# A change to a kernel

A Trainium2 kernel in raw Bass. Each change is traced through the code before it is run; then its result is given, and at the end why.

## The inputs

From the reference program:

~~~python
D_MODEL = 1024
BATCH = 1
SEQ = 256
DEPTH = 2
CHUNK = 64
N_MIXERS = 3
ALPHA = (2.0 * DEPTH) ** 0.25
BETA = (8.0 * DEPTH) ** -0.25
LN_EPS = 1e-5
RMS_EPS = 1e-6
SC_WIDTH = 3
MLA_HEADS = 8
QK_NOPE = 128
QK_ROPE = 64
V_HEAD = 128
Q_LORA = 3 * D_MODEL // 8
KV_LORA = D_MODEL // 4
ROPE_THETA = 10000.0
Q_BLOCK = 128
CONF_WIDTH = 31
D_FF = 4 * D_MODEL
N_A = len(range(0, DEPTH, N_MIXERS))
N_B = len(range(1, DEPTH, N_MIXERS))
N_C = len(range(2, DEPTH, N_MIXERS))
DEPTH_2 = 1
LEFT_CHUNKS = 8
BAND = LEFT_CHUNKS + 1
EPS = 1e-5
D_FF_2 = 2816
SSD_HEADS = 16
SSD_HEAD_DIM = 64
SSD_INNER = SSD_HEADS * SSD_HEAD_DIM
SSD_GROUPS = 2
SSD_STATE = 128
CONV_WIDTH = 4
CONV_DIM = SSD_INNER + 2 * SSD_GROUPS * SSD_STATE
ATT_HEADS = 8
ATT_HEAD_DIM = 64
ATT_INNER = ATT_HEADS * ATT_HEAD_DIM
MAX_REL = 256
MIX_WIDTH = SSD_INNER + ATT_INNER
PROJ_DIM = SSD_INNER + CONV_DIM + SSD_HEADS + 3 * ATT_INNER
_drawn_inputs = setup_inputs
def setup_inputs(seed=0):
    out = dict(first_inputs(seed))
    for name, value in second_inputs(seed + 1).items():
        if name != "x":
            out[name + "_2"] = value
    return out
def setup_inputs(seed=0):
    import zlib
    import numpy as np
    out = dict(_drawn_inputs(seed))
    spreads = {}
    factors = {'mla_g_q': 8.0,
     'mla_g_kv': 8.0,
     'ffn1_norm_2': 5.394,
     'mix_norm_2': 2.936,
     'conv_b_2': 15.315,
     'ssd_norm_2': 27.529,
     'rel_bias_2': 26.563,
     'ffn2_norm_2': 23.028,
     'final_norm_2': 22.773,
     'd_skip_2': 46.108}
    for name, (base, spread) in spreads.items():
        noise = np.random.default_rng([zlib.crc32(name.encode()), seed]).standard_normal(out[name].shape)
        drawn = base * np.exp(spread * noise) if base else spread * noise
        out[name] = __import__('jax').numpy.asarray(drawn.astype(out[name].dtype))
    for name, factor in factors.items():
        out[name] = (out[name] * factor).astype(out[name].dtype)
    return out
~~~

## The kernel

This version passes the check below. Parts that the changes do not touch are left out, as marked.

~~~python
from contextlib import ExitStack
import numpy as np
import concourse.bass as bass
from concourse import mybir
F32 = mybir.dt.float32
F32R = mybir.dt.float32r
BF16 = mybir.dt.bfloat16
ACT = mybir.ActivationFunctionType
ALU = mybir.AluOpType
AX_X = mybir.AxisListType.X
P = 128
TOKENS = 256
TILES = TOKENS // P
D = 1024
KD = D // P
HALF = 512
CHUNK_F = 256
CT = CHUNK_F // P
RING = 4
SLAB = 2048
# ... lines 21 to 45 left out
ROW_SC, ROW_XBC, ROW_XBC_B = 0, SC_TAPS * KD, SC_TAPS * KD + XBC_TAPS * XT
# ... lines 47 to 49 left out
def shape_constants():
    c = np.zeros((P, C_ALL), np.float32)
# ... lines 52 to 64 left out
def two_blocks(nc, t, consts, out):
    FF_CHUNKS = D_FF // CHUNK_F
    SG_CHUNKS = D_FF_2 // CHUNK_F
    SC_CHUNKS = D // CHUNK_F
    N_SC = 4 * SC_CHUNKS
    N_FF = 2 * FF_CHUNKS
    N_MLA = 4 + 4 + 2 + 4
    N_SG = 3 * SG_CHUNKS
# ... lines 73 to 78 stand in the diff
    S_HY = S_SG[0] + N_SG
    N_SLABS = S_SG[1] + N_SG
    width = [SLAB] * N_SLABS
    loads = [1] * N_SLABS
    for s in S_SG:
        loads[s] = loads[s + 1] = 2
    DQ, KV, UQ, UK, UV, WO = S_MLA, S_MLA + 2, S_MLA + 4, S_MLA + 8, S_MLA + 9, S_MLA + 10
# ... lines 86 to 95 left out
    VDT_K = (range(0, 3), range(3, 6), range(6, KD))
# ... lines 97 to 102 left out
    with ExitStack() as ctx:
# ... lines 104 to 107 left out
        raw = sb("raw", [P, RING, SLAB])
        weight_hi = sb("weight_hi", [P, RING, SLAB], F32R)
        weight_lo = sb("weight_lo", [P, RING, SLAB], F32R)
        x_tok = sb("x_tok", [P, TILES, D])
        normed = sb("normed", [P, TILES, D])
        x_parts = sb("x_parts", [P, KD, 2, TOKENS], F32R)
        xh, xl = x_parts[:, :, 0, :], x_parts[:, :, 1, :]
# ... lines 115 to 120 left out
        gain = sb("gain", [P, D])
        bias = sb("bias", [P, D])
        gain2 = sb("gain2", [P, D])
# ... lines 124 to 126 left out
        zeros = sb("zeros", [P, HALF], BF16)
# ... lines 128 to 137 left out
        acc = ctx.enter_context(nc.psum_tensor("acc", [P, 4, HALF], F32))
        up_banks = ctx.enter_context(nc.psum_tensor("up", [P, 4, HALF], F32))
        up = [up_banks[:, i, :] for i in range(4)]
        ident = cst[:, C_ID:C_ID + P]
        tri = cst[:, C_TRI:C_TRI + P]
        after = cst[:, C_AFTER:C_AFTER + P]
# ... lines 144 to 171 left out
        xdt = take(TILES * D, TILES, D)
        xdt_end = take(D)
# ... lines 174 to 189 left out
        first_landed, first_hi, first_lo = sem("first_landed"), sem("first_hi"), sem("first_lo")
        x_landed = [sem(f"x_landed{i}") for i in range(TILES)]
        landed = [sem(f"landed{i}") for i in range(RING)]
        hi_done, lo_done, slab_used = sem("hi_done"), sem("lo_done"), sem("slab_used")
# ... lines 194 to 203 left out
        turned, operand_high, operand_low, acc_part, seeded = (
            sem("turned"), sem("operand_high"), sem("operand_low"), sem("acc_part"), sem("seeded"))
        fresh = Sems("fresh", "sum act hidden turned hi")
        sc = Sems("sc", "c_copied ch_made conv0 y_made y_hi chunk")
        mlp = Sems("mlp", "small_out summed squared hidden_hi chunk")
        glu = Sems("glu", "small_out summed gate hidden hidden_hi chunk")
# ... lines 210 to 214 left out
        def up_view(w):
            return w.rearrange("(k p) n -> p k n", p=P)
        def up_chunks(w):
            return w.rearrange("(k p) (c f) -> p k c f", p=P, f=CHUNK_F)
        def down_chunks(w):
            return w.rearrange("(c j p) n -> p c j n", p=P, j=CT)
        def spread(v, n):
# ... lines 222 to 227 stand in the diff
            return up_banks[:, b:b + CT, TOKENS:HALF]
        def pair(a):
            return a.rearrange("p (f n) -> p f n", f=CT)
        def heads(a, n=8):
            return a.rearrange("p (h d) -> p h d", h=n)
        def per_head(a, n=8):
            return a.unsqueeze(2).to_broadcast([P, n, SSD_HD])
# ... lines 235 to 242 left out
        def _(sp):
            def load(m, dst, src):
                sp.dma_start(dst, src).then_inc(landed[m % RING], 16)
            def place_free(m):
                if m >= RING:
                    sp.wait_ge(lo_done, m - RING + 1)
            sp.dma_start(cst[:, 0:C_TRI], consts[:, 0:C_TRI]).then_inc(ident_landed, 16)
            for tile in range(TILES):
                sp.dma_start(x_tok[:, tile, :], t["x"][0, tile * P:(tile + 1) * P, :]).then_inc(x_landed[tile], 16)
# ... lines 252 to 271 stand in the diff
                first = up_view(t["ff_w1"][i])
                s = S_FF[i]
                for j in range(2):
                    place_free(s + j)
                    load(s + j, raw3(s + j, 4, HALF), first[:, 4 * j:4 * j + 4, 0:HALF])
                place_free(s + 2)
                load(s + 2, raw3(s + 2, KD, CHUNK_F), w1[:, :, 2, :])
                with sp.Fori(0, MLP_PASSES) as it:
                    for j in range(4):
                        sp.wait_ge(lo_done, 4 * it + (s + 3 + j - RING + 1))
                        chunk = 2 * it + (0, 3, 1, 4)[j]
                        slot = (s + 3 + j) % RING
                        if j % 2:
                            sp.dma_start(raw3(slot, KD, CHUNK_F), w1[:, :, bass.ds(chunk, 1), :])\
                              .then_inc(landed[slot], 16)
                        else:
                            sp.dma_start(raw3(slot, CT, D), w2[:, bass.ds(chunk, 1), :, :])\
                              .then_inc(landed[slot], 16)
                e = s + N_FF - 5
                for j, c in enumerate((4, 1, 3, 2, 1)):
                    place_free(e + j)
                    if j == 1:
                        load(e + j, raw3(e + j, KD, CHUNK_F), w1[:, :, FF_CHUNKS - c, :])
                    else:
                        load(e + j, raw3(e + j, CT, D), w2[:, FF_CHUNKS - c, :, :])
            def glu_weights(i):
# ... lines 298 to 301 left out
                for j in range(2):
                    place_free(s + j)
                    dst = raw3(s + j, 4, HALF)
                    for a, w in enumerate((wg, wu)):
                        load(s + j, dst[:, :, a * CHUNK_F:(a + 1) * CHUNK_F], w[:, 4 * j:4 * j + 4, 0, :])
                place_free(s + 2)
                load(s + 2, raw3(s + 2, KD, CHUNK_F), wg[:, :, 1, :])
                with sp.Fori(0, GLU_PASSES) as it:
                    for j in range(12):
                        sp.wait_ge(lo_done, 12 * it + (s + 3 + j - RING + 1))
                        slot = (s + 3 + j) % RING
                        c = 4 * it + j // 3
                        if j % 3 == 1:
                            sp.dma_start(raw3(slot, CT, D), wd[:, bass.ds(c, 1), :, :]).then_inc(landed[slot], 16)
                        else:
                            sp.dma_start(raw3(slot, KD, CHUNK_F), (wu, wg)[j % 3 // 2][:, :, bass.ds(c + 1 + j % 3 // 2, 1), :])\
                              .then_inc(landed[slot], 16)
                e = s + N_SG - 6
                for j, (w, c) in enumerate(((wu, 2), (wd, 3), (wg, 1), (wu, 1), (wd, 2), (wd, 1))):
                    place_free(e + j)
                    dst = raw3(e + j, CT, D) if w is wd else raw3(e + j, KD, CHUNK_F)
                    load(e + j, dst, w[:, SG_CHUNKS - c, :, :] if w is wd else w[:, :, SG_CHUNKS - c, :])
            mlp_weights(0)
            w = up_view(t["mla_w_dq"][0])
            for j in range(2):
                place_free(DQ + j)
                load(DQ + j, raw3(DQ + j, 4, Q_LORA), w[:, 4 * j:4 * j + 4, :])
            w = up_view(t["mla_w_dkv"][0])
            for j in range(2):
                place_free(KV + j)
                dst = raw3(KV + j, 4, KV_COLS)
                load(KV + j, dst[:, :, 0:KV_LORA + ROPE], w[:, 4 * j:4 * j + 4, :])
                load(KV + j, dst[:, :, KV_LORA + ROPE:], w[:, 4 * j:4 * j + 4, KV_LORA:])
            w = up_view(t["mla_w_uq"][0]).rearrange("p k (h c) -> p k h c", h=HEADS)
            for j in range(4):
                place_free(UQ + j)
                dst = raw3(UQ + j, KQ, UQ_COLS)
                for h in range(2):
                    load(UQ + j, dst[:, :, h * NOPE:(h + 1) * NOPE], w[:, :, 2 * j + h, 0:NOPE])
                    r0 = 2 * NOPE + h * ROPE
                    load(UQ + j, dst[:, :, r0:r0 + ROPE], w[:, :, 2 * j + h, NOPE:])
            for m, name in ((UK, "mla_w_uk"), (UV, "mla_w_uv")):
                place_free(m)
                load(m, raw3(m, KKV, D), t[name][0].rearrange("(k p) h d -> p k (h d)", p=P))
            w = down_chunks(t["mla_w_o"][0])
            for j in range(4):
                place_free(WO + j)
                load(WO + j, raw3(WO + j, CT, D), w[:, j, :, :])
# ... lines 350 to 352 left out
            for j, ks in enumerate(VDT_K):
                place_free(HV + j)
                dst = raw3(HV + j, len(ks), VDT)
                load(HV + j, dst[:, :, 0:ATT_INNER], w[:, ks[0]:ks[-1] + 1, V0:V0 + ATT_INNER])
                load(HV + j, dst[:, :, ATT_INNER:], w[:, ks[0]:ks[-1] + 1, DT0:DT0 + SSD_HEADS])
            for s, f0, n in ((HX, XBC0, 6), (HQK, Q0, 4), (HZ, Z0, 4)):
                for j in range(n):
                    place_free(s + j)
                    load(s + j, raw3(s + j, KD, CHUNK_F), w[:, :, f0 + j * CHUNK_F:f0 + (j + 1) * CHUNK_F])
            w = down_chunks(t["w_out_2"][0])
            for j in range(6):
                place_free(HWO + j)
                load(HWO + j, raw3(HWO + j, CT, D), w[:, (4, 5, 0, 1, 2, 3)[j], :, :])
            glu_weights(1)
            for n in range(2 * TILES):
                tile, c = n // 2, slice(n % 2 * HALF, (n % 2 + 1) * HALF)
                sp.wait_ge(norm[7]["tok"], n + 1)
                sp.dma_start(out[0, tile * P:(tile + 1) * P, c], normed[:, tile, c]).then_inc(out_landed, 16)
            sp.wait_ge(out_landed, 32 * TILES)
        @block.gpsimd
        def _(pool):
# ... lines 374 to 378 left out
            nc.gpsimd.memset(zeros[:, :], 0.0).then_inc(zeros_ready, 1)
# ... lines 380 to 427 left out
            norm_rows(5, (gain[:, :], t["mix_norm_2"][0], D))
            pool.dma_start(gain2[:, :], spread(t["ssd_norm_2"][0], D)).then_inc(hy["rows"], 16)
# ... lines 430 to 434 left out
            norm_rows(6, (gain[:, :], t["ffn2_norm_2"][0], D))
# ... lines 436 to 464 left out
            norm_rows(7, (gain[:, :], t["final_norm_2"], D))
            rms_root(7, 4.0 * RMS_EPS)
        @block.scalar
        def _(act):
# ... lines 469 to 473 left out
            def copy(dst, src, **kw):
                return nc.scalar.activation(dst, src, ACT.Copy, **kw)
            def round_slab(m):
                if m >= N_SLABS:
                    return
                act.wait_ge(landed[m % RING], landed_at[m])
                if m >= RING:
                    act.wait_ge(slab_used, m - RING + 1)
                copy(weight_hi[:, m % RING, 0:width[m]], raw[:, m % RING, 0:width[m]]).then_inc(hi_done, 1)
            def round_slab_at(m, off):
                act.wait_ge(landed[m % RING], off * (16 // RING) + landed_at[m])
                act.wait_ge(slab_used, off + (m - RING + 1))
                copy(weight_hi[:, m % RING, 0:width[m]], raw[:, m % RING, 0:width[m]]).then_inc(hi_done, 1)
            def operand_hi(b, between=()):
                for g in range(4):
                    tile, h = g // 2, g % 2
                    act.wait_ge(turned, 4 * b + g + 1)
                    copy(xh[:, 4 * h:4 * h + 4, tile * P:(tile + 1) * P],
                         up[g][:, :].rearrange("p (k n) -> p k n", k=4)).then_inc(operand_high, 1)
                    if g == 1:
                        for m in between:
                            round_slab(m)
            def seed(n, src_ready, factor):
                tile, h = n // 2, n % 2
                act.wait_ge(*src_ready)
                copy(acc[:, n, :], x_tok[:, tile, h * HALF:(h + 1) * HALF], scale=factor).then_inc(seeded, 1)
            def acc_squares(b, last, keep):
                for n in range(2 * TILES):
# ... lines 502 to 504 left out
                    else:
                        act.wait_ge(slab_used, last + 1)
                    nc.scalar.activation(normed[:, tile, h * HALF:(h + 1) * HALF], acc[:, n, :], ACT.Square,
                                         scale=float(D) ** -0.5, accum_out=mean_sq[:, tile, h:h + 1])\
                        .then_inc(norm[b]["squares"], 1)
                    if keep and h:
                        for m in (n - 1, n):
                            copy(x_tok[:, tile, (m % 2) * HALF:(m % 2 + 1) * HALF], acc[:, m, :], scale=0.5)\
                                .then_inc(norm[b]["resid"], 1)
            def mean_squares(b):
                for n in range(2 * TILES):
                    tile, h = n // 2, n % 2
                    c = slice(h * HALF, (h + 1) * HALF)
                    act.wait_ge(norm[b]["resid"], n + 1)
                    nc.scalar.activation(normed[:, tile, c], x_tok[:, tile, c], ACT.Square, scale=float(D) ** -0.5,
# ... lines 520 to 532 stand in the diff
                    if c == 1:
                        for n in range(2 * TILES):
                            seed(n, (x_landed[n // 2], 16), ALPHA)
                    if c:
                        act.wait_ge(sc["ch_made"], c)
                    copy(tmp_a[:, :], up[1][:, :]).then_inc(sc["c_copied"], 1)
                    round_slab(m + 1 + RING)
                    if c == 0:
                        act.wait_ge(cols_turned, 1)
                        copy(cols[:, :], up[3][:, 0:ROWS]).then_inc(cols_ready, 1)
                        act.wait_ge(cols_ready, 1)
                    act.wait_ge(sc["ch_made"], c + 1)
                    if c:
                        act.wait_ge(sc["y_made"], c)
                    for f in range(CT):
                        tap = cols[:, ROW_SC + (SC_TAPS - 1) * KD + CT * c + f:][:, 0:1]
# ... lines 549 to 563 stand in the diff
                        act.wait_ge(fresh["sum"], n + 1)
                    else:
                        act.wait_ge(slab_used, s + 2)
                    nc.scalar.activation((tmp_a, tmp_b)[tile][:, 0:k * P], acc[:, tile, 0:k * P], func)\
                        .then_inc(fresh["act"], 1)
                    round_slab(s + 3 + tile)
                    if tile == 0:
                        seed(2, src_ready, factor)
                        seed(3, src_ready, factor)
                for tile in range(TILES):
                    act.wait_ge(fresh["turned"], TILES * n + tile + 1)
                    copy(hh[:, 0:k, tile * P:(tile + 1) * P], up[2 + tile][:, 0:k * P].rearrange("p (f n) -> p f n", f=k))\
# ... lines 576 to 578 left out
                round_slab(s + 5)
            def mlp_part(i, b):
                s, q, before = S_FF[i], mlp, i * (FF_CHUNKS - 2)
                def small_out(par):
                    copy(pair(tmp_a[:, :]), small_part(2 * par)).then_inc(q["small_out"], 1)
                def hidden_hi(par):
                    copy(hh[:, CT * par:CT * par + CT, :], pair(tmp_c[:, :])).then_inc(q["hidden_hi"], 1)
                first_chunks(i, s, 4, ACT.Relu, (norm[b]["tok"], 2 * TILES), ALPHA)
                act.wait_ge(slab_used, s + 3)
                small_out(0)
                round_slab(s + 6)
                with act.Fori(0, MLP_PASSES) as it:
                    for j in range(4):
# ... lines 592 to 597 left out
                        else:
                            act.wait_ge(slab_used, 4 * it + (n + 1))
# ... lines 600 to 603 left out
                round_slab(n + RING)
                act.wait_ge(q["squared"], before + FF_CHUNKS - 3)
                hidden_hi(0)
                act.wait_ge(slab_used, n + 2)
                act.wait_ge(q["summed"], before + FF_CHUNKS - 3)
                small_out(1)
                round_slab(n + 1 + RING)
                act.wait_ge(slab_used, n + 3)
                act.wait_ge(q["squared"], before + FF_CHUNKS - 2)
                hidden_hi(1)
                round_slab(n + 2 + RING)
            def glu_part(i, b):
                s, q, before = S_SG[i], glu, i * (SG_CHUNKS - 1)
                def small_out(dst, b):
                    copy(pair(dst[:, :]), small_part(b)).then_inc(q["small_out"], 1)
                def gate():
                    nc.scalar.activation(tmp_c[:, :], tmp_a[:, :], ACT.Silu).then_inc(q["gate"], 1)
                def hidden_hi(par):
                    copy(hh[:, CT * par:CT * par + CT, :], pair(tmp_d[:, :])).then_inc(q["hidden_hi"], 1)
                first_chunks(2 + i, s, CT, ACT.Silu, (norm[b]["resid"], 2 * TILES), 2.0)
                act.wait_ge(slab_used, s + 3)
                small_out(tmp_a, 0)
                round_slab(s + 6)
                act.wait_ge(q["summed"], 2 * before + 1)
                gate()
                def chunk(off, c, j, rounded):
                    n = s + 3 + j
                    act.wait_ge(slab_used, off + (n + 1))
                    small_out(tmp_b, 2)
                    rounded(n + RING)
                    act.wait_ge(q["hidden"], c + (before + 1))
                    hidden_hi((c_par(j) + 1) % 2)
                    rounded(n + 1 + RING)
                def next_gate(off, c, j, rounded):
                    n = s + 3 + j
                    act.wait_ge(slab_used, off + (n + 3))
# ... lines 640 to 645 left out
                with act.Fori(0, GLU_PASSES) as it:
                    for j in range(0, 12, 3):
                        rounded = lambda m: round_slab_at(m, 12 * it)
                        chunk(12 * it, 4 * it + j // 3, j, rounded)
                        next_gate(12 * it, 4 * it + j // 3, j, rounded)
                c, j = SG_CHUNKS - 3, 12 * GLU_PASSES
                chunk(0, c, j, round_slab)
                next_gate(0, c, j, round_slab)
                n = s + N_SG - 3
                act.wait_ge(slab_used, n + 1)
                small_out(tmp_b, 2)
                round_slab(n + RING)
                act.wait_ge(q["hidden"], before + SG_CHUNKS - 1)
# ... lines 659 to 662 left out
            act.wait_ge(slab_used, DQ + 2)
# ... lines 664 to 680 left out
            act.wait_ge(slab_used, KV + 2)
            copy(pe_raw[:, 0, :], up[0][:, 0:TOKENS]).then_inc(mla["pe"], 1)
# ... lines 683 to 685 left out
            for j in range(4):
                act.wait_ge(slab_used, UQ + j + 1)
                if j:
                    act.wait_ge(mla["rotated"], j)
                copy(pe_raw[:, (j + 1) % 2, :], up[2 + j % 2][:, 0:TOKENS]).then_inc(mla["pe"], 1)
# ... lines 691 to 694 left out
            for j in range(4):
                if j < 3:
                    act.wait_ge(mla["k_ps"], j + 1)
                else:
                    act.wait_ge(slab_used, UK + 1)
# ... lines 700 to 703 left out
            act.wait_ge(slab_used, UV + 1)
            copy(v_a[:, 0, :].rearrange("p (h n) -> p h n", h=2), acc[:, 0:2, :]).then_inc(mla["v0"], 1)
            def attention(i, scale, prob, s_tile, t_bank, o_hi, o_tiles, lag):
                q = att[i]
                def step(h):
# ... lines 709 to 719 left out
                    if 1 <= h <= HEADS:
# ... lines 721 to 724 left out
                        copy(prob_t[:, g % 2, :], t_bank[:, 0:384]).then_inc(q["t_out"], 1)
                    if h >= lag:
# ... lines 727 to 729 left out
                        copy(o_hi(dst), src).then_inc(q["o_hi"], 1)
# ... lines 731 to 748 left out
            for tile in range(TILES):
                act.wait_ge(slab_used, HV + 3)
                copy(v_b[:, tile, 0:VDT // 2], acc[:, 2 * tile, 0:VDT // 2]).then_inc(hy["v_out"], 1)
# ... lines 752 to 763 left out
            for j in range(6):
                act.wait_ge(slab_used, HX + j + 1)
# ... lines 766 to 778 left out
            def keys_queries(j):
                act.wait_ge(slab_used, HQK + j + 1)
# ... lines 781 to 788 left out
            for g in range(4):
                act.wait_ge(hy["xs_ps"], g + 1)
                copy(y_tok[:, g // 2, g % 2 * HALF:(g % 2 + 1) * HALF], acc[:, g, :]).then_inc(hy["xs_out"], 1)
            keys_queries(1)
            for g in range(SSD_GROUPS):
                act.wait_ge(hy["cb_ps"], g + 1)
                copy(cb_off[:, g, :], up[g][:, P:2 * P]).then_inc(hy["cb_act"], 1)
# ... lines 796 to 799 left out
            for p in range(4):
# ... lines 801 to 810 left out
                act.wait_ge(slab_used, HZ + p + 1)
# ... lines 812 to 819 left out
            round_slab(HZ + 3 + RING)
            for tile in range(TILES):
                act.wait_ge(hy["y_gated"], 1 + tile)
                nc.scalar.activation(z_gate[tile][:, :], y_tok[:, tile, :], ACT.Square, scale=float(D) ** -0.5,
                                     accum_out=sumsq[:, 2 + tile:3 + tile]).then_inc(hy["sumsq"], 1)
            round_slab(HWO + RING)
            for g in range(4):
                act.wait_ge(hy["y_ps_t"], g + 1)
                copy(xh[:, 4 * (g % 2):4 * (g % 2) + 4, (g // 2) * P:(g // 2 + 1) * P],
                     up[g][:, :].rearrange("p (k n) -> p k n", k=4)).then_inc(hy["y_hi"], 1)
            for j in (1, 2, 3):
                round_slab(HWO + j + RING)
# ... lines 832 to 836 left out
        def _(dve):
# ... lines 838 to 843 left out
            def rest(dst, whole, high):
                return vec.tensor_tensor(dst, whole, high.bitcast(F32), ALU.subtract)
            def split_slab(m):
                if m >= N_SLABS:
                    return
                dve.wait_ge(hi_done, m + 1)
                w = width[m]
                rest(weight_lo[:, m % RING, 0:w], raw[:, m % RING, 0:w], weight_hi[:, m % RING, 0:w])\
                    .then_inc(lo_done, 1)
            def split_slab_at(m, off):
                dve.wait_ge(hi_done, off + (m + 1))
                w = width[m]
                rest(weight_lo[:, m % RING, 0:w], raw[:, m % RING, 0:w], weight_hi[:, m % RING, 0:w])\
                    .then_inc(lo_done, 1)
            def halves(a):
                return a.rearrange("p (h n) -> p h n", h=2)
            def operand_lo(b, tiles=range(TILES)):
                for tile in tiles:
                    for h in range(2):
                        g = 2 * tile + h
                        dve.wait_ge(operand_high, 4 * b + g + 1)
                        rest(xl[:, 4 * h:4 * h + 4, tile * P:(tile + 1) * P],
                             up[g][:, :].rearrange("p (k n) -> p k n", k=4),
                             xh[:, 4 * h:4 * h + 4, tile * P:(tile + 1) * P]).then_inc(operand_low, 1)
            def product_done(b, tile, h, last):
# ... lines 869 to 872 left out
                else:
                    dve.wait_ge(slab_used, last + 1)
            HALVES = (slice(0, HALF), slice(HALF, D))
# ... lines 876 to 903 left out
            def rms_norm(b, row, roots_before, rows_landed, tiles=range(TILES), of_acc=False):
                for tile in tiles:
                    dve.wait_ge(norm[b]["rstd"], roots_before + tile + 1)
                    dve.wait_ge(norm[b]["rows"], rows_landed)
                    if b == 5:
                        dve.wait_ge(norm[b]["resid"], 2 * tile + 2)
                    for h, c in enumerate(HALVES):
                        src = acc[:, 2 * tile + h, :] if of_acc else x_tok[:, tile, c]
                        vec.scalar_tensor_tensor(normed[:, tile, c], src, rstd[:, 2 + tile:3 + tile],
# ... lines 913 to 921 stand in the diff
            for c in range(SC_CHUNKS):
                split_slab(m + RING)
                split_slab(m + 1 + RING)
                dve.wait_ge(slab_used, m + 3)
                dve.wait_ge(sc["c_copied"], c + 1)
                vec.tensor_tensor(tmp_b[:, :], up[2][:, :], tmp_a[:, :], ALU.mult).then_inc(sc["ch_made"], 1)
                if c == 0:
                    dve.wait_ge(cols_ready, 1)
                dve.wait_ge(sc["conv0"], CT * (c + 1))
                for back in (1, 2):
                    for f in range(CT):
                        o = f * TOKENS
                        row = ROW_SC + (SC_TAPS - 1 - back) * KD + CT * c + f
                        ins = vec.scalar_tensor_tensor(
                            tmp_c[:, o + back:o + TOKENS], tmp_b[:, o:o + TOKENS - back], cols[:, row:row + 1],
                            tmp_c[:, o + back:o + TOKENS], ALU.mult, ALU.add)
# ... lines 938 to 952 stand in the diff
                return rest(hl[:, CT * par:CT * par + CT, :], pair(whole[:, :]), hh[:, CT * par:CT * par + CT, :])
            def first_chunks(n, s, k, both, ready):
                split_slab(s + 2)
                for tile in range(TILES):
                    dve.wait_ge(fresh["act"], TILES * n + tile + 1)
                    a = (tmp_a, tmp_b)[tile][:, 0:k * P]
                    b = acc[:, tile, k * P:2 * k * P] if both else a
                    vec.tensor_tensor((tmp_c, tmp_d)[tile][:, 0:k * P], a, b, ALU.mult).then_inc(fresh["hidden"], 1)
                    split_slab(s + 3 + tile)
                for tile in range(TILES):
                    dve.wait_ge(fresh["hi"], TILES * n + tile + 1)
                    rest(hl[:, 0:k, tile * P:(tile + 1) * P], up[2 + tile][:, 0:k * P].rearrange("p (f n) -> p f n", f=k),
                         hh[:, 0:k, tile * P:(tile + 1) * P]).then_inc(ready, 1)
                split_slab(s + 5)
            def mlp_part(i):
# ... lines 968 to 974 left out
                first_chunks(i, s, 4, False, q["chunk"])
# ... lines 976 to 978 left out
                with dve.Fori(0, MLP_PASSES) as it:
                    for j in range(4):
                        n = s + 3 + j
                        par = j // 2
                        if j % 2 == 0:
                            dve.wait_ge(q["hidden_hi"], 2 * it + (before + 1 + par))
                            hidden_lo(par, tmp_c).then_inc(q["chunk"], 1)
# ... lines 986 to 991 left out
                hidden_lo(0, tmp_c).then_inc(q["chunk"], 1)
# ... lines 993 to 997 left out
                hidden_lo(1, tmp_c).then_inc(q["chunk"], 1)
                split_slab(n + 2 + RING)
            def glu_part(i):
# ... lines 1001 to 1004 left out
                def gated(c):
                    dve.wait_ge(q["gate"], c)
                    dve.wait_ge(q["summed"], 2 * c)
                    vec.tensor_tensor(tmp_d[:, :], tmp_b[:, :], tmp_c[:, :], ALU.mult).then_inc(q["hidden"], 1)
                first_chunks(2 + i, s, CT, True, q["chunk"])
                summed(2 * before + 1, 0, tmp_a)
                split_slab(s + 6)
                def chunk(c, j, split):
# ... lines 1013 to 1018 left out
                    hidden_lo(par, tmp_d).then_inc(q["chunk"], 1)
# ... lines 1020 to 1024 left out
                with dve.Fori(0, GLU_PASSES) as it:
                    for j in range(0, 12, 3):
                        split = lambda m: split_slab_at(m, 12 * it)
                        chunk(4 * it + j // 3, j, split)
                        next_gate(4 * it + j // 3, j, split)
                c, j = SG_CHUNKS - 3, 12 * GLU_PASSES
                chunk(c, j, split_slab)
                next_gate(c, j, split_slab)
                chunk(c + 1, j + 3, split_slab)
# ... lines 1034 to 1057 left out
            for g, (k, n) in enumerate(((0, 2), (2, 1), (3, 2))):
                dve.wait_ge(mla["t_hi"], g + 1)
                rest(xl[:, k:k + n, :], up[1 + g][:, 0:n * TOKENS].rearrange("p (k n) -> p k n", k=n),
                     xh[:, k:k + n, :]).then_inc(mla["t_lo"], 1)
# ... lines 1062 to 1070 left out
            dve.wait_ge(slab_used, UV + 1)
# ... lines 1072 to 1084 left out
            def attention(i, scale, prob, s_bank, row_max, o_part, o_lo, o_hi, lag, late=False):
                q = att[i]
                def step(h, between=None):
# ... lines 1088 to 1101 left out
                    for g in range(max(h - lag - (late and h == HEADS), 0), h - lag + (not late or h != HEADS - 1)):
                        dve.wait_ge(q["o_hi"], g + 1)
                        dst, src = o_part(g)
                        rest(o_lo(dst), src, o_hi(dst)).then_inc(q["o_lo"], 1)
# ... lines 1106 to 1126 left out
            dve.wait_ge(slab_used, HV + 3)
# ... lines 1128 to 1252 left out
            for g in range(4):
                tile, f = g // 2, g % 2
                dve.wait_ge(hy["y_hi"], g + 1)
                rest(xl[:, 4 * f:4 * f + 4, tile * P:(tile + 1) * P], up[g][:, :].rearrange("p (k n) -> p k n", k=4),
                     xh[:, 4 * f:4 * f + 4, tile * P:(tile + 1) * P]).then_inc(hy["y_lo"], 1)
# ... lines 1258 to 1265 left out
        def _(pe):
            mm = nc.tensor.matmul
            def weights(m, off=0):
                pe.wait_ge(lo_done, off + (m + 1))
            def up_block(dst, m, col, step, k_tiles, x_tile=0, w_tile=0, first=True, last=True):
                for k in range(k_tiles):
                    c = (w_tile + k) * step + col
                    w_h = weight_hi[:, m % RING, c:c + P]
                    w_l = weight_lo[:, m % RING, c:c + P]
                    mm(dst, w_h, xh[:, x_tile + k, :], start=first and k == 0, stop=False)
# ... lines 1276 to 1301 stand in the diff
                    if f and between:
                        between()
                    bank = up[b + f]
                    w_h, w_l = [[w[:, m % RING, k * CHUNK_F + f * P:k * CHUNK_F + f * P + P] for k in range(KD)]
                                for w in (weight_hi, weight_lo)]
                    for k in range(KD):
                        mm(bank.rearrange("p (a n) -> p a n", a=2), w_h[k], x_parts[:, k, :, :], start=k == 0,
                           stop=k == KD - 1, skip_group_check=True)
                    for k in range(KD):
                        ins = mm(bank[:, 0:TOKENS], w_l[k], xh[:, k, :], start=False, stop=k == KD - 1,
                                 skip_group_check=True)
                ins.then_inc(slab_used, 1)
            def token_block(dst, s_h, s_l, w_h, w_l, first, last):
                open_group = dict(skip_group_check=True)
                for d, h, l in zip(dst, w_h, w_l):
                    mm(d, s_h, h, start=first, stop=False, **open_group)
                    mm(d, s_h, l, start=False, stop=False, **open_group)
                for d, h in zip(dst, w_h):
                    ins = mm(d, s_l, h, start=False, stop=last, **open_group)
                return ins
            def down_block(m, s_h, s_l, j, tile, halves, first, last):
                cut = slice(tile * P, (tile + 1) * P)
                c = [slice(j * D + h * HALF, j * D + (h + 1) * HALF) for h in halves]
                return token_block([acc[:, 2 * tile + h, :] for h in halves], s_h(j)[:, cut], s_l(j)[:, cut],
                                   [weight_hi[:, m % RING, x] for x in c], [weight_lo[:, m % RING, x] for x in c],
                                   first, last)
            def down_product(m, s_h, s_l, k_tiles, between=None):
                for j in range(k_tiles):
                    if j and between:
                        between()
                    for tile in range(TILES):
                        ins = down_block(m, s_h, s_l, j, tile, (0, 1), False, False)
                ins.then_inc(slab_used, 1)
            def last_products(b, k_tiles, slabs):
                for tile, halves in ((0, (0, 1)), (1, (0,)), (1, (1,))):
                    for n, (m, s_h, s_l, ready) in enumerate(slabs):
                        if tile == 0:
                            weights(m)
# ... lines 1340 to 1342 left out
                        if tile and halves == (1,):
                            ins.then_inc(slab_used, 1)
                    if halves != (1,):
                        ins.then_inc(acc_part, 1)
            def hidden(par, j0=0):
                return (lambda j: hh[:, CT * par + j0 + j, :]), (lambda j: hl[:, CT * par + j0 + j, :])
            def keep_warm(n):
                for _ in range(n):
                    mm(up[3][:, :], zeros[:, 0:P], zeros[:, :], start=True, stop=True)
            def turn_tile(b, src, tile):
                if b == 0:
                    pe.wait_ge(x_landed[tile], 16)
                for h in range(2):
                    if b:
                        pe.wait_ge(norm[b]["tok"], 2 * tile + h + 1)
                    for j in range(4):
                        f = (4 * h + j) * P
# ... lines 1360 to 1395 stand in the diff
            def fresh_product(b, m, k_tiles, dst, n, tile, middle=lambda: None):
                open_group = dict(skip_group_check=True)
                cut = slice(tile * P, (tile + 1) * P)
                def pieces(j, f):
                    at = (f - k_tiles[j][0]) * n * len(dst)
                    return [(d, slice(at + i * n, at + (i + 1) * n)) for i, d in enumerate(dst)]
                for j, ks in enumerate(k_tiles):
                    weights(m + j)
                    for f in ks:
                        if f % 4 == 0:
                            pe.wait_ge(operand_high, 4 * b + 2 * tile + f // 4 + 1)
                        for d, c in pieces(j, f):
                            mm(d, xh[:, f, cut], weight_hi[:, (m + j) % RING, c], start=f == 0, stop=False, **open_group)
                            mm(d, xh[:, f, cut], weight_lo[:, (m + j) % RING, c], start=False, stop=False, **open_group)
                middle()
                for j, ks in enumerate(k_tiles):
                    for f in ks:
                        if f % 4 == 0:
                            pe.wait_ge(operand_low, 4 * b + 2 * tile + f // 4 + 1)
                        for d, c in pieces(j, f):
                            ins = mm(d, xl[:, f, cut], weight_hi[:, (m + j) % RING, c], start=False, stop=f == KD - 1,
                                     **open_group)
                    if tile:
                        ins.then_inc(slab_used, 1)
                return ins
            BY_FOUR = (range(0, 4), range(4, KD))
            def first_chunks(n, b, src, s, k, ready):
# ... lines 1423 to 1426 left out
                def turn_hidden():
                    for tile in range(TILES):
                        pe.wait_ge(fresh["hidden"], TILES * n + tile + 1)
# ... lines 1430 to 1433 left out
                weights(s + 2)
# ... lines 1435 to 1438 left out
            def mlp_part(i, b, src):
                s, q, before = S_FF[i], mlp, i * FF_CHUNKS
                first_chunks(i, b - 1, src, s, 4, (q["chunk"], before + 2))
                with pe.Fori(0, MLP_PASSES) as it:
                    for j in range(4):
                        m = s + 3 + j
                        weights(m, 4 * it)
                        if j % 2:
                            wide_product(m, (2, 0)[j // 2])
                        else:
                            pe.wait_ge(q["chunk"], 2 * it + (before + 1 + j // 2))
                            down_product(m, *hidden(j // 2), CT)
                m = s + N_FF - 5
                weights(m)
                pe.wait_ge(q["chunk"], before + FF_CHUNKS - 3)
                down_product(m, *hidden(0), CT)
                weights(m + 1)
                wide_product(m + 1, 2)
                weights(m + 2)
                pe.wait_ge(q["chunk"], before + FF_CHUNKS - 2)
                down_product(m + 2, *hidden(1), CT)
                last_products(b, CT, [(m + 3, *hidden(0), lambda: pe.wait_ge(q["chunk"], before + FF_CHUNKS - 1)),
                                      (m + 4, *hidden(1), lambda: pe.wait_ge(q["chunk"], before + FF_CHUNKS))])
            def glu_part(i, b, src):
                s, q, before, sums = S_SG[i], glu, i * (SG_CHUNKS + 1), 2 * i * (SG_CHUNKS - 1)
                first_chunks(2 + i, b - 1, src, s, CT, (q["chunk"], before + 2))
                def up_and_down(off, c, m, par):
                    weights(m, off)
                    pe.wait_ge(q["chunk"], c + (before + 2))
                    wide_product(m, 2)
                    weights(m + 1, off)
                    down_product(m + 1, *hidden(par), CT)
                def next_gate(off, c, m):
                    weights(m + 2, off)
# ... lines 1473 to 1482 left out
                weights(m)
                pe.wait_ge(q["chunk"], before + SG_CHUNKS - 2 + 2)
                wide_product(m, 2)
                last_products(b, CT, [(m + 1, *hidden(1), lambda: None),
                                      (m + 2, *hidden(0), lambda: pe.wait_ge(q["chunk"], before + SG_CHUNKS + 1))])
# ... lines 1488 to 1509 left out
            for j in range(2):
                up_block(up[0][:, 0:TOKENS], KV + j, KV_LORA, KV_COLS, 4, 4 * j, 0, j == 0, j == 1)\
                    .then_inc(slab_used, 1)
            def partner(r):
# ... lines 1514 to 1516 left out
                mm(acc[:, 3, 0:TOKENS], swap, pe_raw[:, r % 2, :], start=True, stop=True).then_inc(mla["swapped"], 1)
# ... lines 1518 to 1526 left out
            for j in range(4):
# ... lines 1528 to 1532 left out
                up_block(up[2 + j % 2][:, 0:TOKENS], UQ + j, 2 * NOPE, UQ_COLS, KQ).then_inc(slab_used, 1)
# ... lines 1534 to 1537 left out
            for j in range(4):
                for f in range(2):
                    ins = up_block(up[j][:, f * TOKENS:(f + 1) * TOKENS], UK, (2 * j + f) * NOPE, D, KKV, KQ)
                ins.then_inc(mla["k_ps"] if j < 3 else slab_used, 1)
# ... lines 1542 to 1553 left out
            ins.then_inc(slab_used, 1)
# ... lines 1555 to 1627 left out
            for j in range(6):
# ... lines 1629 to 1632 left out
                if j == 3:
# ... lines 1634 to 1638 left out
                    mm(acc[:, 2, 64:64 + SSD_HEADS], tri, adt_tile(0), start=True, stop=True).then_inc(hy["cum_ps"], 1)
# ... lines 1640 to 1689 left out
            for p in range(4):
# ... lines 1691 to 1702 left out
                token_product(HZ + p, lambda t: acc[:, 1, t * TOKENS:(t + 1) * TOKENS], CHUNK_F, CHUNK_F, KD, 0,
                              True, True).then_inc(slab_used, 1)
# ... lines 1705 to 1728 left out
            ins.then_inc(slab_used, 1)
# ... lines 1730 to 1756 left out
~~~

## The check

Each version is built for the chip and then run in the instruction-level simulator with its race detector on. The run must end, and the outputs must be finite and agree with the reference within bounds. A version can fail by a data race, a semaphore race, a deadlock, NaN or inf, wrong values, a read of memory that it has not written, or a refusal by the build. The simulator fills memory that was never written with NaN and refuses most reads of bytes that still belong to an earlier tile.

## Change 1, to the kernel above

~~~diff
--- before.py
+++ after.py
@@ -73,6 +73,7 @@
     MLP_PASSES, GLU_PASSES = (FF_CHUNKS - 4) // 2, (SG_CHUNKS - 3) // 4
     N_HY = 2 + 1 + 6 + 4 + 4 + 6
     S_SC = 0
+    DOWN = [S_SC + n for n in (9, 13, 14, 15)]
     S_FF = [S_SC + N_SC, S_SC + N_SC + N_FF + N_MLA]
     S_MLA = S_FF[0] + N_FF
     S_SG = [S_FF[1] + N_FF, S_FF[1] + N_FF + N_SG + N_HY]
@@ -222,6 +223,8 @@
             return v.rearrange("(a n) -> a n", a=1).to_broadcast([P, n])
         def raw3(m, a, b):
             return raw[:, m % RING, 0:a * b].rearrange("p (a b) -> p a b", a=a)
+        def columns(a, f):
+            return a[:, 0, :].rearrange("p (k n) -> p k n", k=KD)[:, :, f * P:(f + 1) * P]
         def main_part(b):
             return up_banks[:, b:b + CT, 0:TOKENS]
         def small_part(b):
@@ -252,20 +255,19 @@
             w_in = up_view(t["sc_w_in"][0])
             w_out = down_chunks(t["sc_w_out"][0])
             m = S_SC
-            for c in range(SC_CHUNKS + 1):
+            for c in range(SC_CHUNKS + 2):
                 for part in range(3 if c < SC_CHUNKS else 0):
                     place_free(m)
                     f0 = part * D + c * CHUNK_F
-                    k0 = 0
+                    n0 = 0
                     if m == 0:
-                        k0 = KD // 2
-                        sp.dma_start(raw3(m, KD, CHUNK_F)[:, 0:k0, :], w_in[:, 0:k0, f0:f0 + CHUNK_F])\
-                            .then_inc(first_landed, 16)
-                    load(m, raw3(m, KD, CHUNK_F)[:, k0:, :], w_in[:, k0:, f0:f0 + CHUNK_F])
+                        n0 = P
+                        sp.dma_start(raw3(m, KD, CHUNK_F)[:, :, 0:n0], w_in[:, :, f0:f0 + n0]).then_inc(first_landed, 16)
+                    load(m, raw3(m, KD, CHUNK_F)[:, :, n0:], w_in[:, :, f0 + n0:f0 + CHUNK_F])
                     m += 1
-                if c:
+                if c >= 2:
                     place_free(m)
-                    load(m, raw3(m, CT, D), w_out[:, c - 1, :, :])
+                    load(m, raw3(m, CT, D), w_out[:, c - 2, :, :])
                     m += 1
             def mlp_weights(i):
                 w1, w2 = up_chunks(t["ff_w1"][i]), down_chunks(t["ff_w2"][i])
@@ -520,13 +522,13 @@
                                          accum_out=mean_sq[:, tile, h:h + 1]).then_inc(norm[b]["squares"], 1)
             operand_hi(0)
             act.wait_ge(first_landed, 16)
-            copy(weight_hi[:, 0, 0:SLAB // 2], raw[:, 0, 0:SLAB // 2]).then_inc(first_hi, 1)
+            copy(columns(weight_hi, 0), columns(raw, 0)).then_inc(first_hi, 1)
             act.wait_ge(landed[0], landed_at[0])
-            copy(weight_hi[:, 0, SLAB // 2:], raw[:, 0, SLAB // 2:]).then_inc(hi_done, 1)
+            copy(columns(weight_hi, 1), columns(raw, 1)).then_inc(hi_done, 1)
             for m in range(1, RING):
                 round_slab(m)
             m = S_SC
-            for c in range(SC_CHUNKS + 1):
+            for c in range(SC_CHUNKS):
                 if c < SC_CHUNKS:
                     round_slab(m + RING)
                     act.wait_ge(slab_used, m + 2)
@@ -549,15 +551,19 @@
                         nc.scalar.activation(tmp_c[:, f * TOKENS:(f + 1) * TOKENS],
                                              tmp_b[:, f * TOKENS:(f + 1) * TOKENS], ACT.Copy, scale=tap)\
                             .then_inc(sc["conv0"], 1)
+                    if c >= 2:
+                        round_slab(m + 2 + RING)
+                        act.wait_ge(slab_used, DOWN[c - 2] + 1)
                     act.wait_ge(sc["y_made"], c + 1)
                     copy(hh[:, CT * (c % 2):CT * (c % 2) + CT, :],
                          tmp_d[:, :].rearrange("p (f n) -> p f n", f=CT)).then_inc(sc["y_hi"], 1)
-                    round_slab(m + 2 + RING)
+                    if c < 2:
+                        round_slab(m + 2 + RING)
                     m += 3
-                if 0 < c < SC_CHUNKS:
-                    if c < SC_CHUNKS - 1:
-                        round_slab(m + RING)
+                if c == 2:
+                    round_slab(m + RING)
                     m += 1
+            round_slab(m + RING)
             def first_chunks(n, s, k, func, src_ready, factor):
                 for tile in range(TILES):
                     if tile == 0:
@@ -913,9 +919,9 @@
                                                  row[:, c], ALU.mult, ALU.mult).then_inc(norm[b]["tok"], 1)
             operand_lo(0)
             dve.wait_ge(first_hi, 1)
-            rest(weight_lo[:, 0, 0:SLAB // 2], raw[:, 0, 0:SLAB // 2], weight_hi[:, 0, 0:SLAB // 2]).then_inc(first_lo, 1)
+            rest(columns(weight_lo, 0), columns(raw, 0), columns(weight_hi, 0)).then_inc(first_lo, 1)
             dve.wait_ge(hi_done, 1)
-            rest(weight_lo[:, 0, SLAB // 2:], raw[:, 0, SLAB // 2:], weight_hi[:, 0, SLAB // 2:]).then_inc(lo_done, 1)
+            rest(columns(weight_lo, 1), columns(raw, 1), columns(weight_hi, 1)).then_inc(lo_done, 1)
             for m in range(1, RING):
                 split_slab(m)
             m = S_SC
@@ -938,15 +944,18 @@
                     then(ins)
                 b_bank = up[3 if c % 2 else 0]
                 vec.tensor_tensor(tmp_d[:, :], b_bank[:, :], tmp_c[:, :], ALU.mult).then_inc(sc["y_made"], 1)
+                if c >= 2:
+                    split_slab(m + 2 + RING)
                 dve.wait_ge(sc["y_hi"], c + 1)
                 rest(hl[:, CT * (c % 2):CT * (c % 2) + CT, :], tmp_d[:, :].rearrange("p (f n) -> p f n", f=CT),
                      hh[:, CT * (c % 2):CT * (c % 2) + CT, :]).then_inc(sc["chunk"], 1)
-                split_slab(m + 2 + RING)
+                if c < 2:
+                    split_slab(m + 2 + RING)
                 m += 3
-                if c:
-                    if c < SC_CHUNKS - 1:
-                        split_slab(m + RING)
+                if c == 2:
+                    split_slab(m + RING)
                     m += 1
+            split_slab(m + RING)
             layer_norm(1, S_SC + N_SC - 1, 32, "tok")
             operand_lo(1)
             def hidden_lo(par, whole):
@@ -1276,26 +1285,32 @@
                     mm(dst, w_h, xl[:, x_tile + k, :], start=False, stop=False)
                     ins = mm(dst, w_l, xh[:, x_tile + k, :], start=False, stop=last and k == k_tiles - 1)
                 return ins
-            def up_product(m, bank, b=None):
+            def up_product(m, bank):
+                for f in range(CT):
+                    ins = up_block(bank[:, f * TOKENS:(f + 1) * TOKENS], m, f * P, CHUNK_F, KD)
+                ins.then_inc(slab_used, 1)
+            def first_product(m, bank):
                 for f in range(CT):
                     dst = bank[:, f * TOKENS:(f + 1) * TOKENS]
-                    if b is None:
-                        ins = up_block(dst, m, f * P, CHUNK_F, KD)
-                        continue
                     w_h, w_l = [[w[:, m % RING, k * CHUNK_F + f * P:k * CHUNK_F + f * P + P] for k in range(KD)]
                                 for w in (weight_hi, weight_lo)]
+                    if m == 0 and f == 0:
+                        pe.wait_ge(operand_high, 4)
+                        pe.wait_ge(first_hi, 1)
+                    else:
+                        pe.wait_ge(hi_done, m + 1)
                     for k in range(KD):
-                        if (f, k) == (0, 0):
-                            pe.wait_ge(operand_low, 4 * b + 1)
-                        if f == 0 and k in (0, KD // 2):
-                            pe.wait_ge(operand_high, 4 * b + 3 + k // 4)
-                            if b == 0:
-                                pe.wait_ge(*((lo_done, 1) if k else (first_lo, 1)))
                         mm(dst, w_h[k], xh[:, k, :], start=k == 0, stop=False)
-                        mm(dst, w_l[k], xh[:, k, :], start=False, stop=False)
-                    pe.wait_ge(operand_low, 4 * b + 4)
+                    if m == 0 and f == 0:
+                        pe.wait_ge(operand_low, 4)
                     for k in range(KD):
-                        ins = mm(dst, w_h[k], xl[:, k, :], start=False, stop=k == KD - 1)
+                        mm(dst, w_h[k], xl[:, k, :], start=False, stop=False)
+                    if m == 0 and f == 0:
+                        pe.wait_ge(first_lo, 1)
+                    else:
+                        weights(m)
+                    for k in range(KD):
+                        ins = mm(dst, w_l[k], xh[:, k, :], start=False, stop=k == KD - 1)
                 ins.then_inc(slab_used, 1)
             def wide_product(m, b, between=None):
                 for f in range(CT):
@@ -1360,36 +1375,38 @@
                         ins = nc.tensor.transpose(up[2 * tile + h][:, j * P:(j + 1) * P], src[:, tile, f:f + P], ident)
                     ins.then_inc(turned, 1)
             pe.wait_ge(zeros_ready, 4)
-            keep_warm(8)
+            for n in range(8):
+                mm(acc[:, n % 4, :], zeros[:, 0:P], zeros[:, :], start=True, stop=True)
             pe.wait_ge(ident_landed, 16)
             for tile in range(TILES):
                 turn_tile(0, x_tok, tile)
             m = S_SC
             for c in range(SC_CHUNKS):
                 if c == 1:
-                    for n in range(10):
-                        mm(acc[:, n % 4, :], zeros[:, 0:P], zeros[:, :], start=True, stop=True)
                     pe.wait_ge(cols_ready, 1)
-                if c:
-                    weights(m)
-                up_product(m, up[3 if c % 2 else 0], 0 if c == 0 else None)
-                weights(m + 1)
-                if c:
-                    pe.wait_ge(sc["c_copied"], c)
-                up_product(m + 1, up[1])
                 if c == 0:
+                    first_product(m, up[0])
+                    first_product(m + 1, up[1])
                     pe.wait_ge(const_landed, 64)
                     nc.tensor.transpose(up[3][:, 0:ROWS], rows[:, :], ident[0:ROWS, 0:ROWS]).then_inc(cols_turned, 1)
-                weights(m + 2)
-                if c:
+                    first_product(m + 2, up[2])
+                else:
+                    weights(m)
+                    if c >= 2:
+                        pe.wait_ge(sc["y_made"], c - 1)
+                    up_product(m, up[3 if c % 2 else 0])
+                    weights(m + 1)
+                    pe.wait_ge(sc["c_copied"], c)
+                    up_product(m + 1, up[1])
+                    weights(m + 2)
                     pe.wait_ge(sc["ch_made"], c)
-                up_product(m + 2, up[2])
+                    up_product(m + 2, up[2])
                 m += 3
-                if 0 < c < SC_CHUNKS - 1:
+                if c >= 2:
                     weights(m)
-                    pe.wait_ge(sc["chunk"], c)
+                    pe.wait_ge(sc["chunk"], c - 1)
                     pe.wait_ge(seeded, 4)
-                    down_product(m, *hidden((c - 1) % 2), CT)
+                    down_product(m, *hidden(c % 2), CT)
                     m += 1
             last_products(1, CT, [(m + j, *hidden(j), lambda c=SC_CHUNKS - 1 + j: pe.wait_ge(sc["chunk"], c))
                                   for j in range(2)])
~~~

### Trace

1. Hunks in order.
 - `DOWN` lists the slabs of the four down products: 9, 13, 14, 15.
 - `columns(a, f)` is a strided view of slab slot 0.
 - SP: down slabs are loaded one chunk later, and slab 0 is loaded by column halves (`raw`, `first_landed`, `landed[0]`).
 - ACT: slab 0 is rounded by column halves (`first_hi`, `hi_done`). The chunk loop is re-ordered, with a new wait on `slab_used` before `hh` is written.
 - DVE: slab 0 is split by column halves (`first_lo`, `lo_done`), and the `split_slab` calls move.
 - PE: `up_product` loses its `b` form; `first_product` is new (banks `up[0..2]`; `operand_high`, `operand_low`, `first_hi`, `first_lo`, `hi_done`).
 - PE: the warm-up goes to `acc`, and the chunk loop is re-ordered with a wait on `y_made`.

2. Does the slab numbering agree on every queue? SP loops c = 0..5: slabs 0-2; 3-5; 6-8 then down chunk 0 as slab 9; 10-12 then down chunk 1 as 13; c = 4 gives 14; c = 5 gives 15. The total is 16 = `4 * SC_CHUNKS`. PE consumes 0-2, 3-5, 6-8 and 9, 10-12 and 13, then `last_products` takes 14 and 15. `DOWN` matches these numbers.

3. Does ACT round every slab once and in order? 0-3 come first. c=0 rounds 4, 5, 6. c=1 (m=3) rounds 7, 8, 9. c=2 (m=6) rounds 10, 11, then 12 before its `hh` copy; m=9, and `round_slab(13)`; m=10. c=3 rounds 14, 15, 16; m=13; after the loop comes 17. The old loop also ended at 17, so the later `round_slab(s + 3 + tile)` sequence starts from the same state. DVE: 4-6, 7-9, 10-12 and 13, 14-16, 17. Both sequences are contiguous, so `hi_done` and `lo_done` still number the slabs.

4. Can c=2 lock up? ACT waits for `slab_used` 10 before `copy(hh...)`. PE reaches slab 9 after `weights(9)` (split by DVE at c=1), `sc["chunk"]` at 1 (DVE at c=0) and `seeded` at 4 (ACT at c=1). PE's slabs 6-8 need `y_made` 1, `c_copied` 2 and `ch_made` 2, all from c=0 and c=1. DVE meanwhile stands at `split_slab(12)`, needing ACT's round of 12, which precedes ACT's wait and of `slab_used` needs only 9. No cycle appears. At c=3 ACT needs `slab_used` 14, and PE's slab 13 needs chunk 2 and `lo_done` 14, both supplied earlier. That closes too.

5. Are `hh` and `hl` reused safely? Parity 0 is rewritten at c=2 after slab 9, which read `hidden(0)`, and parity 1 at c=3 after slab 13, which read `hidden(1)`. DVE's `hl` write follows `y_hi`, and hence ACT's wait. The last products take chunk 2 on parity 0 with chunk count 3, and chunk 3 on parity 1 with count 4. The pairing is right.

6. Does slab 0's column split cover its bytes? SP writes `[:, :, 0:128]` for `first_landed` and `[:, :, 128:256]` for `landed[0]`. `columns` views the 2048 columns as k=8, n=256 and takes 128 at f*128. `first_product` reads columns `k*256 + f*128`; f=0 waits for `first_hi` and `first_lo`, f=1 for `hi_done` 1 and `lo_done` 1. Every byte is written before its read.

7. Is the warm-up into `acc` harmful? It runs on PE before the transposes. ACT's seeds come at c=1, after ACT has met `slab_used` 5, so PE's writes lie behind them. The Trainium skill's PSUM page says matmul writes set the `has_written` bits, so the seeds are added to, as the later `start=False` products require.

8. Who still holds `up[0]` when `first_product(0, up[0])` begins? `turn_tile(0, ...)` puts the transposed x into `up[2 * tile + h]`, that is `up[0]` to `up[3]`. ACT reads all four in `operand_hi(0)`, incrementing `operand_high` to 4. DVE reads all four in `operand_lo(0)`: for g=0 it waits for `operand_high` 1 and executes `rest(xl..., up[0], xh...)`, incrementing `operand_low` to 1.

9. The removed block contained `if (f, k) == (0, 0): pe.wait_ge(operand_low, 4 * b + 1)`, standing before the first matmul into `up[0]`. That was the wait for DVE's read of this bank. In the new code, at m=0 and f=0, the lines before the first matmul are `pe.wait_ge(operand_high, 4)` and `pe.wait_ge(first_hi, 1)`. Eight matmuls `mm(dst, w_h[k], xh[:, k, :], start=k == 0, ...)` then write `up[0][:, 0:256]`. Only after them does `pe.wait_ge(operand_low, 4)` stand.

10. Does another chain supply the lost order? `operand_high` comes from ACT copies gated by `turned`, a PE semaphore. `first_hi` comes from an ACT copy after `operand_hi(0)` and `first_landed`; `first_landed` comes from an SP DMA of slab 0, for which `place_free(0)` waits on nothing. `operand_hi(0)` waits only on `turned`. PE's earlier waits, `zeros_ready`, `ident_landed` and `x_landed`, are met by GpSimd memsets and SP loads that wait on nothing from DVE, and cannot cover a read of the transposes' results. No DVE completion after `turned` reaches PE before the matmul.

11. So DVE's read of `up[0]` for g=0 and PE's write of `up[0]` columns 0-255 are unordered. DVE may begin once `operand_high` is 1 while PE starts after 4, which makes DVE likely to be earlier, but likelihood is not an order. The PSUM page of the Trainium skill states that a TensorE write with a VectorE read in one bank and quadrant collides. If the write lands first, `xl` for the first four k tiles of tile 0 would also be computed from a partial product.

12. The other banks of the first chunk: `up[1]`, `up[2]` and the `cols` transpose into `up[3]` all come after `operand_low` 4 on PE's queue, so they are covered. At c=1 `up[3]` is covered by `cols_ready`; at c=2 `up[0]` by `y_made` 1; at c=3 `up[3]` by `y_made` 2.

13. Weighing: slab order, `hh` reuse, column halves and progress all close. The one fault is the lost `operand_low` wait before the first matmul into `up[0]`. It is present on every schedule as a missing order, early in the run and ahead of any output comparison. The forecast is a data race on PSUM bank `up[0]` between PE's matmul and DVE's `operand_lo(0)`.

Verdict before the run: it fails with a data race (chance of passing: 6 in 100).

### Result

The version failed with a data race.

~~~text
PsumBankConflict: PSUM bank conflict (core 0): PE WRITE(up) and the earlier DVE READ(up) both use PSUM bank 4, partitions 0-31, and nothing orders them: the earlier instruction is DVE instruction #1 and engine PE is only synchronized with DVE instructions through #0.
Prior Instruction I-1954 : DVE TensorTensor wait:S[operand_high]>=1 out=[dt.float32r@x_parts_set+256:[[4096, 128], [512, 4], [1, 128]]] in=[dt.float32@up_set:[[2048, 128], [1, 512]], dt.float32@x_parts_set:[[4096, 128], [512, 4], [1, 128]]] op=AluOpType.subtract  update:S[operand_low]++1
Current Instruction I-3338 :  PE Matmult wait:S[first_hi]>=1 out=[dt.float32@up_set:[[2048, 128], [1, 256]]] in=[dt.float32r@x_parts_set:[[4096, 128], [1, 256]], dt.float32r@weight_hi_set:[[8192, 128], [1, 128]]] start_tensor_calc=True stop_tensor_calc=False tile_size=(128, 128) tile_position=(0, 0) 
~~~

## Trying a fix

Step 11 found this fault. The earlier access, DVE #1, is the `rest` for g=0 of `operand_lo(0)`, reading `up[0]` (bank 4); the later is PE's first matmul of `first_product`. PE needs `operand_low` 1 there, the count that read posts.

~~~diff
--- before.py
+++ after.py
@@ -1297,4 +1297,5 @@
                     if m == 0 and f == 0:
                         pe.wait_ge(operand_high, 4)
+                        pe.wait_ge(operand_low, 1)
                         pe.wait_ge(first_hi, 1)
                     else:
~~~

`operand_low` 1 is posted by the DVE read of `up[0]`, so the first write comes after it. DVE needs only `operand_high` 1 for that, and its later increments follow in DVE order, so neither a cycle nor a semaphore race appears. The other banks stay behind `operand_low` 4. The remaining risk is a fault further on, in the re-ordered chunk loop or left-out lines, that this early stop hid; the printed waits there close. Chance of passing: 90 in 100.

The patched version passed the check.

The pass confirms that this one missing order stopped the run, and that nothing later in the change fails the check; the patched version was not run on a chip. The patch cures the fault and keeps the whole change. It gives up only the overlap of PE's first eight matmuls with DVE's g=0 read. Moving `pe.wait_ge(operand_low, 4)` up to the same place would also close it, but would order more than needed.

## Why change 1 failed

The deciding rule is in the Trainium skill's PSUM page: TensorE writing while VectorE reads one bank and quadrant raises `PSUM_COLLISION`, and colliding readers mostly get wrong data. Before the change, `pe.wait_ge(operand_low, 4 * b + 1)` at `(f, k) == (0, 0)` protected the bank. A chip would be harmed where the two overlap or where the write lands before the read; how often either happens was not measured.

The trace in hindsight. The forecast was right. Steps 8 to 11 decided it, and the message's output `[1, 256]` matches the columns 0-255 that step 11 names.

One sentence of step 11 is too wide. The matmuls that run ahead of `operand_low` 4 write only columns 0-255 of `up[0]`, which hold the first two k tiles of tile 0, so `xl` could be computed from a partial product for those two and not for the first four. The forecast does not rest on that sentence.

The patched version adds only the one wait and passes, which supports the closures in steps 2 to 7 and 12 on slab order, progress, column halves, `hh` reuse and the other banks. The trace named no second fault, and the run showed none.

To carry over. When matmuls are regrouped so that a wait moves later, check whether that wait also guarded another engine's read of the PSUM bank that the first matmul overwrites, and whether any remaining wait carries the completion of that read.
